# Scheduling edges for the step masks and for the small forget-gate lower-bound chain

A Trainium2 kernel in Tile, reviewed for correctness before it was run.

## The reference

~~~python
import jax, jax.numpy as jnp
from jax import lax
import numpy as np
D_MODEL = 1024
BATCH = 1
SEQ = 256
DEPTH = 2
MEM_LEN = 256
GROUP_WIDTH = D_MODEL // 2
D_MIX = 3 * GROUP_WIDTH
MOBA_HEAD_DIM = 64
MOBA_HEADS = GROUP_WIDTH // MOBA_HEAD_DIM
MOBA_BLOCK = 256
MOBA_TOPK = 3
MOBA_Q_CHUNK = 16
HGRN_HEAD_DIM = 128
HGRN_HEADS = GROUP_WIDTH // HGRN_HEAD_DIM
HGRN_CHUNK = 64
MEM_HEAD_DIM = 128
MEM_HEADS = GROUP_WIDTH // MEM_HEAD_DIM
ROPE_THETA = 500000.0
ROPE_DIM = MOBA_HEAD_DIM // 4
NORM_EPS = 1e-6
IN_COLS = 3 * GROUP_WIDTH + 3 * GROUP_WIDTH + GROUP_WIDTH + D_MIX
kernel_name = "hymba_moba_hgrn2_memxattn_block"
def rms_norm(x, g):
    xf = x.astype(jnp.float32)
    y = xf * lax.rsqrt(jnp.mean(xf * xf, axis=-1, keepdims=True) + NORM_EPS)
    return (y * g.astype(jnp.float32)).astype(x.dtype)
def partial_rope(x, positions):
    half = ROPE_DIM // 2
    inv_freq = ROPE_THETA ** (-jnp.arange(half, dtype=jnp.float32) / half)
    ang = positions.astype(jnp.float32)[..., None] * inv_freq
    cos = jnp.cos(ang)[:, :, None, :]
    sin = jnp.sin(ang)[:, :, None, :]
    xr = x[..., :ROPE_DIM].astype(jnp.float32)
    x1, x2 = xr[..., :half], xr[..., half:]
    rot = jnp.concatenate([x1 * cos - x2 * sin, x2 * cos + x1 * sin], axis=-1).astype(x.dtype)
    return jnp.concatenate([rot, x[..., ROPE_DIM:]], axis=-1)
def moba_attention(q, k, v):
    B, S, H, D = q.shape
    BLK, QC = MOBA_BLOCK, MOBA_Q_CHUNK
    nb = -(-S // BLK)
    pad = nb * BLK - S
    topk = min(MOBA_TOPK, nb)
    kbh = jnp.pad(k, ((0, 0), (0, pad), (0, 0), (0, 0))).reshape(B, nb, BLK, H, D).transpose(0, 3, 1, 2, 4)
    vbh = jnp.pad(v, ((0, 0), (0, pad), (0, 0), (0, 0))).reshape(B, nb, BLK, H, D).transpose(0, 3, 1, 2, 4)
    kmean = jnp.mean(kbh.astype(jnp.float32), axis=3)
    scale = D ** -0.5
    nqc = S // QC
    qch = q.reshape(B, nqc, QC, H, D).transpose(1, 0, 3, 2, 4)
    bi = jnp.arange(B)[:, None, None, None]
    hi = jnp.arange(H)[None, :, None, None]
    blk_ids = jnp.arange(nb)
    def one_chunk(args):
        ci, qi = args
        start = ci * QC
        own = start // BLK
        qpos = start + jnp.arange(QC)
        gate = jnp.einsum('bhqd,bhnd->bhqn', qi.astype(jnp.float32), kmean)
        gate = jnp.where(blk_ids < own, gate, -jnp.inf)
        _, sel = lax.top_k(gate, topk)
        sel_ok = sel < own
        k_sel = kbh[bi, hi, sel]
        v_sel = vbh[bi, hi, sel]
        s_sel = jnp.einsum('bhqd,bhqkld->bhqkl', qi, k_sel).astype(jnp.float32) * scale
        s_sel = jnp.where(sel_ok[..., None], s_sel, -jnp.inf).reshape(B, H, QC, topk * BLK)
        k_own = lax.dynamic_index_in_dim(kbh, own, axis=2, keepdims=False)
        v_own = lax.dynamic_index_in_dim(vbh, own, axis=2, keepdims=False)
        kpos = own * BLK + jnp.arange(BLK)
        s_own = jnp.einsum('bhqd,bhld->bhql', qi, k_own).astype(jnp.float32) * scale
        s_own = jnp.where(kpos[None, :] <= qpos[:, None], s_own, -jnp.inf)
        p = jax.nn.softmax(jnp.concatenate([s_sel, s_own], axis=-1), axis=-1).astype(v.dtype)
        p_sel = p[..., :topk * BLK].reshape(B, H, QC, topk, BLK)
        p_own = p[..., topk * BLK:]
        return (jnp.einsum('bhqkl,bhqkld->bhqd', p_sel, v_sel)
                + jnp.einsum('bhql,bhld->bhqd', p_own, v_own))
    o = lax.map(one_chunk, (jnp.arange(nqc), qch))
    return o.transpose(1, 0, 3, 2, 4).reshape(B, S, H, D)
def hgrn2_chunkwise(q, f_logit, i, lb):
    B, S, H, DK = q.shape
    DV = i.shape[-1]
    C = HGRN_CHUNK
    NC = S // C
    fl = f_logit.astype(jnp.float32)
    qf = jax.nn.silu(q.astype(jnp.float32))
    log_f = jnp.logaddexp(jnp.log(lb), jnp.log1p(-lb) + jax.nn.log_sigmoid(fl))
    kf = (1.0 - lb) * jax.nn.sigmoid(-fl)
    vf = i.astype(jnp.float32)
    def to_chunks(t):
        return t.reshape(B, NC, C, H, t.shape[-1]).transpose(1, 0, 3, 2, 4)
    causal = jnp.tril(jnp.ones((C, C), dtype=bool))
    def step(state, inp):
        qc, lfc, kc, vc = inp
        A = jnp.cumsum(lfc, axis=2)
        diff = A[:, :, :, None, :] - A[:, :, None, :, :]
        decay = jnp.exp(jnp.where(causal[:, :, None], diff, -jnp.inf))
        scores = jnp.einsum('bhtd,bhtsd,bhsd->bhts', qc, decay, kc)
        o = (jnp.einsum('bhts,bhsv->bhtv', scores, vc)
             + jnp.einsum('bhtd,bhdv->bhtv', qc * jnp.exp(A), state))
        A_end = A[:, :, -1:, :]
        state = (jnp.exp(A_end[:, :, 0, :])[..., None] * state
                 + jnp.einsum('bhsd,bhsv->bhdv', kc * jnp.exp(A_end - A), vc))
        return state, o
    s0 = jnp.zeros((B, H, DK, DV), jnp.float32)
    _, o = lax.scan(step, s0, (to_chunks(qf), to_chunks(log_f), to_chunks(kf), to_chunks(vf)))
    return o.transpose(1, 0, 3, 2, 4).reshape(B, S, H, DV)
def memory_attention(q, k, v):
    scale = q.shape[-1] ** -0.5
    s = jnp.einsum('bshd,bmhd->bhsm', q, k).astype(jnp.float32) * scale
    p = jax.nn.softmax(s, axis=-1).astype(v.dtype)
    return jnp.einsum('bhsm,bmhd->bshd', p, v)
def setup_inputs(seed: int = 0) -> dict:
    key = jax.random.key(seed)
    ks = jax.random.split(key, 14)
    f32 = jnp.float32
    def gain(k, shape):
        return 1.0 + 0.02 * jax.random.normal(k, shape, f32)
    return {
        "x": jax.random.normal(ks[0], (BATCH, SEQ, D_MODEL), f32),
        "mem": jax.random.normal(ks[1], (BATCH, MEM_LEN, D_MODEL), f32),
        "positions": jnp.tile(jnp.arange(SEQ, dtype=jnp.int32)[None, :], (BATCH, 1)),
        "norm_g": gain(ks[2], (DEPTH, D_MODEL)),
        "w_in": jax.random.normal(ks[3], (DEPTH, D_MODEL, IN_COLS), f32) * D_MODEL ** -0.5,
        "w_out": jax.random.normal(ks[4], (DEPTH, D_MIX, D_MODEL), f32) * D_MIX ** -0.5,
        "moba_q_norm": gain(ks[5], (DEPTH, MOBA_HEAD_DIM)),
        "moba_k_norm": gain(ks[6], (DEPTH, MOBA_HEAD_DIM)),
        "hgrn_lb_logits": 0.5 * jax.random.normal(ks[7], (DEPTH, GROUP_WIDTH), f32),
        "hgrn_o_norm": gain(ks[8], (DEPTH, HGRN_HEAD_DIM)),
        "mem_norm_g": gain(ks[9], (DEPTH, D_MODEL)),
        "w_mem_kv": jax.random.normal(ks[10], (DEPTH, D_MODEL, 2 * GROUP_WIDTH), f32) * D_MODEL ** -0.5,
        "mem_q_norm": gain(ks[11], (DEPTH, MEM_HEAD_DIM)),
        "mem_k_norm": gain(ks[12], (DEPTH, MEM_HEAD_DIM)),
    }
def reference(x, mem, positions, norm_g, w_in, w_out, moba_q_norm, moba_k_norm, hgrn_lb_logits,
              hgrn_o_norm, mem_norm_g, w_mem_kv, mem_q_norm, mem_k_norm):
    B, S, _ = x.shape
    M = mem.shape[1]
    G = GROUP_WIDTH
    lb_all = jnp.cumsum(jax.nn.softmax(hgrn_lb_logits.astype(jnp.float32), axis=0), axis=0)
    lb_all = lb_all - lb_all[0:1]
    split_points = [G * n for n in range(1, 8)]
    for l in range(DEPTH):
        h = rms_norm(x, norm_g[l])
        proj = h @ w_in[l]
        q_a, k_a, v_a, q_h, f_h, i_h, q_m, z = jnp.split(proj, split_points, axis=-1)
        qa = partial_rope(rms_norm(q_a.reshape(B, S, MOBA_HEADS, MOBA_HEAD_DIM), moba_q_norm[l]), positions)
        ka = partial_rope(rms_norm(k_a.reshape(B, S, MOBA_HEADS, MOBA_HEAD_DIM), moba_k_norm[l]), positions)
        va = v_a.reshape(B, S, MOBA_HEADS, MOBA_HEAD_DIM)
        o_a = moba_attention(qa, ka, va).reshape(B, S, G)
        o_h = hgrn2_chunkwise(q_h.reshape(B, S, HGRN_HEADS, HGRN_HEAD_DIM),
                              f_h.reshape(B, S, HGRN_HEADS, HGRN_HEAD_DIM),
                              i_h.reshape(B, S, HGRN_HEADS, HGRN_HEAD_DIM),
                              lb_all[l].reshape(HGRN_HEADS, HGRN_HEAD_DIM))
        o_h = rms_norm(o_h, hgrn_o_norm[l]).astype(x.dtype).reshape(B, S, G)
        kv_m = rms_norm(mem, mem_norm_g[l]) @ w_mem_kv[l]
        k_m, v_m = jnp.split(kv_m, 2, axis=-1)
        km = rms_norm(k_m.reshape(B, M, MEM_HEADS, MEM_HEAD_DIM), mem_k_norm[l])
        vm = v_m.reshape(B, M, MEM_HEADS, MEM_HEAD_DIM)
        qm = rms_norm(q_m.reshape(B, S, MEM_HEADS, MEM_HEAD_DIM), mem_q_norm[l])
        o_m = memory_attention(qm, km, vm).reshape(B, S, G)
        y = jnp.concatenate([o_a, o_h, o_m], axis=-1) * jax.nn.silu(z)
        x = x + y @ w_out[l]
    return x
_drawn_inputs = setup_inputs
def setup_inputs(seed=0):
    import zlib
    import numpy as np
    out = dict(_drawn_inputs(seed))
    spreads = {}
    factors = {'norm_g': 3.959,
     'moba_q_norm': 8.0,
     'moba_k_norm': 8.0,
     'hgrn_lb_logits': 3.071,
     'hgrn_o_norm': 6.325,
     'mem_norm_g': 8.0,
     'mem_q_norm': 8.0,
     'mem_k_norm': 8.0}
    for name, (base, spread) in spreads.items():
        noise = np.random.default_rng([zlib.crc32(name.encode()), seed]).standard_normal(out[name].shape)
        drawn = base * np.exp(spread * noise) if base else spread * noise
        out[name] = __import__('jax').numpy.asarray(drawn.astype(out[name].dtype))
    for name, factor in factors.items():
        out[name] = (out[name] * factor).astype(out[name].dtype)
    return out
~~~

## The kernel before

This version passed the check below.

Parts that the change does not touch are left out, as marked.

~~~python
import math
from contextlib import ExitStack, nullcontext
from fractions import Fraction
import numpy as np
import concourse.bass as bass
import concourse.tile as tile
from concourse import mybir
from concourse._compat import with_exitstack
from concourse.masks import make_identity
F32 = mybir.dt.float32
F32R = mybir.dt.float32r
BF = mybir.dt.bfloat16
I32 = mybir.dt.int32
U8 = mybir.dt.uint8
AF = mybir.ActivationFunctionType
OP = mybir.AluOpType
AX = mybir.AxisListType
PS = bass.MemoryType.PSUM
D = 1024
S = 256
DEPTH = 2
G = 512
NCOL = 10 * G
DMIX = 3 * G
EPS = 1e-6
THETA = 500000.0
HALF = 8
NEG = -1e30
MAGIC = 1.5 * 2.0 ** 23
QA, KA, VA, QH, FH, IH, QM, ZA, ZH, ZM = range(10)
GR_MEM, GR_NORM, GR_LB, GR_O, GR_MQ, GR_MK = 0, 16, 32, 40, 42, 44
NG = 46
A_, H_, M_ = 0, 1, 2
RAW_BUFS, WH_BUFS, WL_BUFS = 4, 3, 3
DMA_AHEAD, H_AHEAD, L_AHEAD = 5, 3, 2
WARM = 17
KT_ORDER = (4, 5, 6, 7, 0, 1, 2, 3, 8, 9, 10, 11)
@with_exitstack
def hymba_kernel(ctx: ExitStack, tc: tile.TileContext, x, mem, mem_t, positions, w_in, w_out, w_mem_kv,
                 gains, moba_g, out):
    nc = tc.nc
    cst = ctx.enter_context(tc.tile_pool(name="cst", bufs=1))
    sb = ctx.enter_context(tc.tile_pool(name="sb", bufs=1))
    psum = ctx.enter_context(tc.tile_pool(name="psum", bufs=1, space=PS))
    away = ctx.enter_context(tc.tile_pool(name="away", bufs=1, space=bass.MemoryType.DRAM))
    def dram(t, off, ap):
        return bass.AP(tensor=t.tensor, offset=t.offset + off, ap=ap)
    def acc_tile():
        return psum.tile([128, 512], F32, name="acc", tag="acc", bufs=4)
# ... lines 50 to 61 left out
    def side_tile():
        held["sd"] += 1
        assert held["sd"] <= 4
        return psum.tile([128, 512], F32, name="sd", tag="sd", bufs=4)
    def rel(what="sd", n=1):
        held[what] -= n
    def small(name, n):
        return sb.tile([128, n], F32, name=name, tag=name, bufs=2)
    def across(dst, src, n, stage=None, free=None, name=None, q=None, behind=None, pace=(2, 4)):
# ... lines 71 to 75 left out
        blk = sb.tile([128, 4, n * 32], F32, name="blk", tag=tag, bufs=1)
# ... lines 77 to 85 left out
        there = away.tile([4, 32, 4, n * 32], F32, name="there", tag="there", bufs=5)
# ... lines 87 to 111 left out
    N = {}
    def in_turn(*names):
        for a, b in zip(names, names[1:]):
            tc.add_manual_dep(N[b].ins, N[a].ins.name,
# ... lines 116 to 124 left out
    KV = 2 * G
# ... lines 126 to 142 left out
    def load(dst, src):
        tc.keep_in_program_order(nc.sync.dma_start(dst, src))
    def dma_to(n):
        while st["dma"] < min(n, len(chunks)):
            i = st["dma"]
            ap = chunks[i][1]
            raws[i] = sb.tile([128, 1024], F32, name="wr", tag="wr", bufs=RAW_BUFS)
            load(raws[i], ap)
            st["dma"] += 1
    def dma_half(j):
        if j == 0:
            raws[0] = sb.tile([128, 1024], F32, name="wr", tag="wr", bufs=RAW_BUFS)
# ... lines 155 to 158 left out
    def split(h, lo, a):
        T["ACT"] = nc.scalar.copy(h, a)
        T["DVE"] = nc.vector.tensor_tensor(lo, a, h.bitcast(F32), op=OP.subtract)
        for e in ("ACT", "DVE"):
            tc.keep_in_program_order(T[e])
    def behind(e):
        ins = T.pop(e, None)
        return tc.issue_after(ins.ins) if ins is not None else nullcontext()
    def h_to(n):
        while st["h"] < min(n, len(chunks)):
            i = st["h"]
            whs[i] = sb.tile([128, 1024], F32R, name="wh", tag="wh", bufs=WH_BUFS)
            g = chunks[i][2]
            if g is None:
                with behind("ACT"):
                    N["wh", i] = nc.scalar.copy(whs[i], raws[i])
            else:
                for sl in parts(i):
                    with behind("ACT"):
                        N["wh", i] = nc.scalar.activation(whs[i][:, sl], raws[i][:, sl], AF.Copy, scale=gT[:, g:g + 1])
            st["h"] += 1
    def l_to(n):
        while st["l"] < min(n, len(chunks)):
            i = st["l"]
            wls[i] = sb.tile([128, 1024], F32R, name="wl", tag="wl", bufs=WL_BUFS)
# ... lines 184 to 187 left out
            else:
                for sl in parts(i):
# ... lines 190 to 193 left out
                    if i == 0:
                        tc.keep_in_program_order(ins)
                N["wl", i] = ins
            st["l"] += 1
    active = []
    done = set()
    T = {}
# ... lines 201 to 228 left out
    def mm_row(o, a, b, s=True, e=True):
        ins = nc.tensor.matmul(o, lhsT=a, rhs=b, start=s, stop=e)
        tc.keep_in_program_order(ins)
        return ins
    def group_b(th, tl):
# ... lines 234 to 250 left out
    def group_kv(th, tl, km, vm):
        acc = [[acc_tile() for _ in range(2)] for _ in range(2)]
        def part(c, g):
            i = c + c0
            wH, wL = whs[i][:, g * 512:(g + 1) * 512], wls[i][:, g * 512:(g + 1) * 512]
            for t in range(2):
                ts = slice(t * 128, (t + 1) * 128)
                for j, (x, y) in enumerate(((th, wH), (tl, wH), (th, wL))):
                    N["kv", i, g, t, j] = nc.tensor.matmul(acc[g][t], lhsT=x[:, c, ts], rhs=y, start=c == 0 and j == 0,
                                                           stop=c == 7 and j == 2)
# ... lines 261 to 284 left out
    def group_a(thl, each, of=None):
        pair = None
        for h in range(4):
# ... lines 288 to 297 left out
            if h % 2 == 0:
                pair = sb.tile([128, 512], F32, name="as", tag="as", bufs=3)
            spawn(g_sum(of, h, pair[:, (h % 2) * 256:(h % 2) * 256 + 256], acc, each(h - 1, pair) if h % 2 else None))
            slot(True)
    def g_sum(of, h, o, acc, then):
        lo = sb.tile([128, 256], F32, name="al", tag="al", bufs=2)
        N["al", of, h] = nc.scalar.copy(lo, acc[:, 256:])
        N["sum", of, h] = N["sum", h] = T["sum"] = nc.vector.tensor_tensor(o, acc[:, :256], lo, op=OP.add)
        if then is not None:
            yield
            yield from then
    gT = cst.tile([128, NG], F32, name="gT")
    mraw = [sb.tile([128, 4, 256], F32, name=f"mraw{t}", tag=f"hq{t}", bufs=1) for t in range(2)]
    memr = [sb.tile([128, D], F32, name="memr", tag="P", bufs=2) for t in range(2)]
    held["P"] += 2
    xs = sb.tile([128, 2, D], F32, name="xs")
    pos_i = cst.tile([128, 2], I32, name="pos_i")
    mg = cst.tile([128, 2, 2, 64], F32, name="mg")
# ... lines 316 to 339 left out
    zb = cst.tile([128, 256], BF, name="zb")
    nc.vector.memset(zb, 0.0)
    dm = cst.tile([128, 1], F32, name="dm")
# ... lines 343 to 348 left out
    ident = cst.tile([128, 128], F32, name="ident")
    make_identity(nc, ident)
    pw = cst.tile([128, 16], F32, name="pw")
    nc.gpsimd.memset(pw, -0.5)
    invf = (np.float64(THETA) ** (-np.arange(HALF) / HALF)).astype(np.float32)
    fr = cst.tile([128, HALF], F32, name="fr")
    for j in range(HALF):
        nc.gpsimd.memset(fr[:, j:j + 1], float(invf[j]))
    si = cst.tile([128, 1], I32, name="si")
    nc.gpsimd.iota(si, pattern=[[1, 1]], base=0, channel_multiplier=1)
    mTh = sb.tile([128, 8, 256], F32R, name="mTh")
    mTl = sb.tile([128, 8, 256], F32R, name="mTl")
    def m_split(k0, k1):
        src = mraw[k0 // 4][:, k0 % 4:k0 % 4 + k1 - k0]
        if k0 == 0:
            tc.keep_in_program_order(nc.vector.tensor_copy(mTh[:, k0:k1], src))
        else:
            nc.scalar.copy(mTh[:, k0:k1], src)
        ins = nc.vector.tensor_tensor(mTl[:, k0:k1], src, mTh[:, k0:k1].bitcast(F32), op=OP.subtract)
        if k0 < 2:
            tc.keep_in_program_order(ins)
    def g_msplit():
        for k in (2, 4, 6):
# ... lines 372 to 380 left out
    rm = cst.tile([128, 2], F32, name="rm")
    rm2 = cst.tile([128, 2], F32, name="rm2")
    hT = sb.tile([128, 8, 2, 256], F32R, name="hT")
# ... lines 384 to 398 left out
    def g_norm(l):
        yield from take("PTh", "PTl")
        xn = [sb.tile([128, D], F32, name="xn", tag=t, bufs=1) for t in ("PTh", "PTl")]
# ... lines 402 to 414 left out
        for kp in range(4):
            yield from room("sd")
            pt = side_tile()
            for j in range(2):
                k = kp * 2 + j
                for t in range(2):
                    ins = nc.tensor.transpose(pt[:, j * 256 + t * 128:j * 256 + (t + 1) * 128],
                                              xn[t][:, k * 128:(k + 1) * 128], ident)
                    if l == 0:
                        tc.keep_in_program_order(ins)
            for j in range(2):
                k = kp * 2 + j
# ... lines 427 to 437 left out
    def g_norm_far(l):
        yield from take("PTh", "PTl")
        xn = [sb.tile([128, D], F32, name="xn", tag=t, bufs=1) for t in ("PTh", "PTl")]
# ... lines 441 to 446 left out
        for t in range(2):
# ... lines 448 to 451 left out
            if t == 0:
                xT = sb.tile([128, D], F32, name="xT", tag="hq0", bufs=1)
# ... lines 454 to 485 left out
    mk = cst.tile([128, 8, 32], U8, name="mk")
    hSd = cst.tile([128, 8, 32], F32, name="hSd")
    cm = cst.tile([128, 256], F32, name="cm")
    sc8 = cst.tile([128, 2, 2, HALF], F32, name="sc8")
    rtA = cst.tile([128, 2, 2, 2, 64], F32, name="rtA")
    rtB = cst.tile([128, 2, 2, 2, 16], F32, name="rtB")
    gkq = cst.tile([128, 2], F32, name="gkq")
    hST = sb.tile([128, 4, 2, 128], F32, name="hST")
    def g_setup():
        two_pi = []
        rest = Fraction(314159265358979323846264338327950288419716939937510, 10 ** 50) * 2
        for i in range(4):
            q = Fraction(1, 2 ** (9 + 12 * i))
            two_pi.append(float(rest // q * q))
            rest -= rest // q * q
        while "rx0" not in done:
# ... lines 502 to 504 left out
        rt = sb.tile([128, 8, 2 * HALF], F32, name="rt", tag="hX", bufs=1)
# ... lines 506 to 527 left out
        periods(1, 11, 0.0)
        in_turn("rm", "period")
        take(1, 11, 0, 1)
        take(0, 22, 2)
        yield
        periods(2, 0, 0.0)
        take(2, 0, 0, 1)
        while "rk0" not in done:
            yield
        take(1, 11, 2)
        in_turn("rk", "step")
        take(1, 11, 3)
        take(2, 0, 2)
        take(0, 22, 3)
        for q in range(2):
            periods(q, 0, 0.25 * q)
            take(q, 0, 0, 1, 2, dst=rt[:, 6 + q])
            yield
        nc.gpsimd.tensor_scalar(a2[:, 1], a2[:, 1], math.pi / 2, None, op0=OP.add)
        N["angles"] = nc.gpsimd.tensor_scalar(rt[:, 6:8], rt[:, 6:8], 3.1415925, -3.1415925, op0=OP.min, op1=OP.max)
        nc.gpsimd.memset(hST, 0.0)
        nc.gpsimd.memset(cm, 0.0)
        nc.gpsimd.affine_select(cm[:, 128:], cm[:, 128:], pattern=[[-1, 128]], compare_op=OP.is_ge, fill=NEG,
                                base=0, channel_multiplier=1)
        nc.gpsimd.memset(hSd, 0.0)
        d = sb.tile([128, 3, 32], I32, name="ti", tag=f"yl{H_}", bufs=1)
        for q, w in enumerate((1, 2, 8)):
            nc.gpsimd.iota(d[:, q], pattern=[[1, 32 // w], [0, w]], base=0, channel_multiplier=0)
        sp = small("sp", 3)
        xf = sb.tile([128, 3, 32], F32, name="xf", tag=f"yh{H_}", bufs=1)
        for q, w in enumerate((0, 1, 3)):
            j = sp[:, q:q + 1].bitcast(I32)
            nc.vector.tensor_scalar(j, si, 31, w, op0=OP.bitwise_and, op1=OP.logical_shift_right)
            nc.vector.tensor_tensor(d[:, q], d[:, q], j.to_broadcast([128, 32]), op=OP.subtract)
        N["steps"] = nc.gpsimd.tensor_copy(xf, d)
        in_turn("rk", "steps")
        in_turn("angles", "steps")
        while "gated" not in done:
            yield
        N["sin"] = nc.scalar.activation(sc8, a2, AF.Sin)
        in_turn("q gate", ("wh", 19), "sin")
        nc.gpsimd.tensor_scalar(sn, sc8[:, 0], -1.0, None, op0=OP.mult)
        for l in range(DEPTH):
            for q in (1, 0):
                g = mg[:, q, l]
                A = rtA[:, l, q]
                B = rtB[:, l, q]
                def gb(a, n):
                    return g[:, None, a:a + n].to_broadcast([128, 2, n])
                nc.gpsimd.tensor_tensor(A[:, :, 0:8], sc8[:, 1], gb(0, 8), op=OP.mult)
                nc.gpsimd.tensor_tensor(A[:, :, 8:16], sc8[:, 1], gb(8, 8), op=OP.mult)
                N["plain"] = nc.gpsimd.tensor_copy(A[:, :, 16:64], gb(16, 48))
                in_turn("angles", "plain")
                nc.gpsimd.tensor_tensor(B[:, :, 0:8], sn, gb(8, 8), op=OP.mult)
                N["table", l, q] = nc.gpsimd.tensor_tensor(B[:, :, 8:16], sc8[:, 0], gb(0, 8), op=OP.mult)
                if l == 0 and q == 1:
                    for j, (q, least) in enumerate(((0, 0), (0, 1), (1, 1), (1, 2), (1, 3), (2, 1), (2, 2), (2, 3))):
                        N["mask of steps", j] = nc.gpsimd.tensor_scalar(mk[:, j], xf[:, q], float(least), None, op0=OP.is_ge)
                    in_turn(("table", 0, 1), ("mask of steps", 0))
                if l == 0:
                    yield
    setup = g_setup()
    zh = sb.tile([128, 2, 512], F32, name="zh")
    zT = {br: sb.tile([128, 1024], F32, name=f"zT{br}") for br in (A_, M_)}
    for tag, n, bufs in (("PTh", 1792, 1), ("PTl", 1792, 1), ("hX", 512, 1), ("qk", 1024, 1), ("sq", 512, 2),
                         ("vmh", 1024, 1), ("vml", 1024, 1), ("kmh", 1024, 1), ("kml", 1024, 1), ("as", 512, 3),
                         ("al", 256, 2), ("hF", 1024, 1), ("sg", 512, 2), ("ih", 1024, 1),
                         *((f"y{c}{br}", 1024, 1) for br in (H_, A_, M_) for c in "hl"), ("hT1", 512, 1), ("blk", 1536, 1)):
        for _ in range(bufs):
            sb.tile([128, n], F32, name="place", tag=tag, bufs=bufs)
    def heads(t, n):
        return t.rearrange("p (h d) -> p h d", h=n)
    def sumsq(dst, acc, n, of=None, t=0):
        sq = sb.tile([128, 512], F32, name="sq", tag="sq", bufs=2)
        N["sq", of, t] = nc.scalar.activation(sq, acc, AF.Square)
        N["ss", of, t] = nc.vector.tensor_reduce(dst, heads(sq, n), AX.X, OP.add)
    def rsq(name, ss, n, width):
        ms = small(name + "m", n)
        N["ms", name] = nc.vector.tensor_scalar(ms, ss, 1.0 / width, EPS, op0=OP.mult, op1=OP.add)
        r = small(name + "r", n)
        nc.gpsimd.tensor_tensor(r, ms, pw[:, :n], op=OP.pow)
        return r
    def g_km(l, acc):
        ss = small("ssk", 8)
        kn = sb.tile([128, 2, 512], F32, name="kn", tag="qk", bufs=1)
        N["kn", 0] = nc.vector.tensor_copy(kn[:, 0], acc[0])
        N["kn", 1] = nc.scalar.copy(kn[:, 1], acc[1])
        yield
        for t in range(2):
            sumsq(ss[:, t * 4:t * 4 + 4], kn[:, t], 4, "km", t)
        yield
        while "rm" not in done:
            yield
        ms = small("msk", 8)
        for t in range(2):
            N["msk", t] = nc.vector.tensor_scalar(ms[:, t * 4:t * 4 + 4], ss[:, t * 4:t * 4 + 4], rm2[:, t:t + 1], EPS,
                                                  op0=OP.mult, op1=OP.add)
        r = small("rk", 8)
        nc.gpsimd.tensor_tensor(r, ms, pw[:, :8], op=OP.pow)
        for t in range(2):
            ins = nc.gpsimd.tensor_scalar(r[:, t * 4:t * 4 + 4], r[:, t * 4:t * 4 + 4], rm[:, t:t + 1], None, op0=OP.mult)
        N["rk"] = ins
        done.add(f"rk{l}")
        yield 3
        for t in range(2):
            nc.vector.tensor_tensor(heads(kn[:, t], 4), heads(kn[:, t], 4),
                                    r[:, t * 4:t * 4 + 4][:, :, None].to_broadcast([128, 4, 128]), op=OP.mult)
        yield 3
        kmh = sb.tile([128, 1024], F32R, name="kmh", tag="kmh", bufs=1)
        kt = sb.tile([128, 1024], F32, name="kml", tag="kml", bufs=1)
        kml = kt.bitcast(F32R)
        g = gkq[:, l:l + 1]
        yield from across(kt.rearrange("p (q r) -> p q r", q=4), kn.rearrange("p t s -> p (t s)"), 8)
        while f"ih{l}" not in done:
            yield
        yield 5
        tc.keep_in_program_order(nc.scalar.activation(kmh, kt, AF.Copy, scale=g))
        tc.keep_in_program_order(nc.vector.scalar_tensor_tensor(kml, in0=kt, scalar=g, in1=kmh.bitcast(F32),
                                                                op0=OP.mult, op1=OP.subtract))
        T["km"] = kmh, kml
        done.add(f"km{l}")
    def g_vm(l, acc):
        vmh = sb.tile([128, 2, 512], F32R, name="vmh", tag="vmh", bufs=1)
        vml = sb.tile([128, 2, 512], F32R, name="vml", tag="vml", bufs=1)
        while "rm" not in done:
            yield
        for t in range(2):
            N["vmh", t] = nc.scalar.activation(vmh[:, t], acc[t], AF.Copy, scale=rm[:, t:t + 1])
            N["vml", t] = nc.vector.scalar_tensor_tensor(vml[:, t], in0=acc[t], scalar=rm[:, t:t + 1],
                                                         in1=vmh[:, t].bitcast(F32), op0=OP.mult, op1=OP.subtract)
        T["vm"] = vmh, vml
        yield
    lbs = cst.tile([128, 2, 4], F32, name="lbs")
    def g_lb():
        lg = gT[:, GR_LB:GR_LB + 8]
        mx = small("lbm", 4)
        nc.vector.tensor_tensor(mx, lg[:, 0:4], lg[:, 4:8], op=OP.max)
        d = small("lbd", 8)
        for q in range(2):
            nc.vector.tensor_tensor(d[:, q * 4:q * 4 + 4], lg[:, q * 4:q * 4 + 4], mx, op=OP.subtract)
        e = small("lbe", 8)
        N["lbe"] = nc.scalar.activation(e, d, AF.Exp)
        tc.keep_in_program_order(N["lbe"])
        yield
        sm = small("lbs_", 4)
        nc.vector.tensor_tensor(sm, e[:, 0:4], e[:, 4:8], op=OP.add)
        ri = small("lbi", 4)
        nc.vector.reciprocal(ri, sm)
        p = small("lbp", 8)
        for q in range(2):
            nc.vector.tensor_tensor(p[:, q * 4:q * 4 + 4], e[:, q * 4:q * 4 + 4], ri, op=OP.mult)
        c = small("lbc", 4)
        nc.vector.tensor_tensor(c, p[:, 0:4], p[:, 4:8], op=OP.add)
        nc.vector.tensor_tensor(lbs[:, 0], c, p[:, 0:4], op=OP.subtract)
        N["lbs"] = nc.vector.tensor_scalar(lbs[:, 1], lbs[:, 0], -1.0, 1.0, op0=OP.mult, op1=OP.add)
    def g_f(l, h0, acc):
        cs = slice(h0 * 256, h0 * 256 + 512)
        if h0 == 0:
            T["F"] = sb.tile([128, 1024], F32, name="hF", tag="hF", bufs=1)
            T["K"] = sb.tile([128, 1024], F32, name="hK", tag="hq1", bufs=1)
        f, k = T["F"], T["K"]
        nc.scalar.activation(f[:, cs], acc, AF.Sigmoid)
        nc.scalar.activation(k[:, cs], acc, AF.Sigmoid, scale=-1.0)
        yield
        if l > 0:
            for h in (h0, h0 + 1):
                hs = slice(h * 256, h * 256 + 256)
                nc.vector.tensor_scalar(f[:, hs], f[:, hs], lbs[:, 1, h:h + 1], lbs[:, 0, h:h + 1],
                                        op0=OP.mult, op1=OP.add)
                nc.vector.tensor_scalar(k[:, hs], k[:, hs], lbs[:, 1, h:h + 1], None, op0=OP.mult)
    def pairs(a, n):
        return a.rearrange("p (n m) -> p n m", m=n)
    def g_q(l, h0, acc):
        cs = slice(h0 * 256, h0 * 256 + 512)
        if h0 == 0:
            yield from take("PTh", "PTl")
            T["Q"] = sb.tile([128, 512, 3], F32, name="hQ1", tag="PTh", bufs=1)
        sg = sb.tile([128, 512], F32, name="sg", tag="sg", bufs=2)
        N["q gate"] = nc.scalar.activation(sg, acc, AF.Sigmoid)
        if h0 == 2:
            done.add("gated")
        yield
        nc.vector.tensor_tensor(T["Q"][:, h0 * 128:h0 * 128 + 256, 0:2], pairs(acc, 2), pairs(sg, 2), op=OP.mult)
        if h0 == 2:
            spawn(g_hgrn(l))
    def g_ih(l, acc):
        T["ih"] = sb.tile([128, 2, 512], F32, name="ih", tag="ih", bufs=1)
        for t in range(2):
            N["ih", t] = nc.scalar.copy(T["ih"][:, t], acc[t])
        yield 2
        done.add(f"ih{l}")
    def g_va(l, acc):
        T["va"] = sb.tile([128, 2, 512], F32, name="va", tag="hq1", bufs=1)
        for t in range(2):
            N["va", t] = nc.scalar.copy(T["va"][:, t], acc[t])
        yield 2
        done.add(f"va{l}")
    def g_zh(l, acc):
        for t in range(2):
            sg = sb.tile([128, 512], F32, name="sg", tag="sg", bufs=2)
# ... lines 728 to 731 left out
    def g_zt(l, br, h0, acc):
        while f"exps{l}" not in done:
            yield
        sg = sb.tile([128, 512], F32, name="sg", tag="sg", bufs=2)
        with tc.issue_after(T["exp"].ins):
            N["sg", br, h0] = nc.scalar.activation(sg, acc, AF.Sigmoid)
        yield
# ... lines 739 to 741 left out
    def y_tiles(br):
        if f"y{br}" not in T:
            T[f"y{br}"] = [sb.tile([128, 4, 256], F32R, name=f"y{c}{br}", tag=f"y{c}{br}", bufs=1) for c in "hl"]
        return T[f"y{br}"]
    def y_store(l, br, u, po):
        yh, yl = (a.rearrange("p k s -> p (k s)")[:, u * 512:(u + 1) * 512] for a in y_tiles(br))
        ys = sb.tile([128, 512], F32, name="ys", tag="sq", bufs=2)
# ... lines 749 to 768 left out
    def g_hgrn(l):
        Q, K, F = T["Q"], T["K"], T["F"]
# ... lines 771 to 774 left out
        def carry(m, Tm, src, dst=None):
# ... lines 776 to 783 left out
            if m < 64:
                T2 = sb.tile([128, n], F32, name=f"hT{m}", tag=f"hT{m}", bufs=1)
# ... lines 786 to 795 left out
        def keep(g, j, n, lo, hi):
            def part(a):
                return a.rearrange("p a (n m) -> p a n m", m=n)[:, :, :, lo:hi]
            nc.vector.copy_predicated(part(hSd), part(mk[:, j][:, None, :].to_broadcast([128, 8, 32])), g)
        def blocks(q, m):
            b = 8 // m
            return lambda c: q[:, c * b:c * b + b, 1:7].rearrange("p g a i -> p g (a i)") if b > 1 \
                else q[:, c, 1:7].rearrange("p a i -> p (a i)")[:, None, :]
        def keeps(g, m):
            for k, (lo, hi, at) in enumerate(((1, 4, 0), (2, 4, 3), (3, 4, 5))):
                keep(g[:, :, :, at * m:(at + hi - lo) * m], (2 if m == 2 else 5) + k, 4 * m, lo * m, hi * m)
            rel()
# ... lines 808 to 810 left out
        Tm = sb.tile([128, 512], F32, name="hT1", tag="hT1", bufs=1)
        nc.vector.tensor_tensor(Tm, F2[:, :, 0], F2[:, :, 1], op=OP.mult)
        yield 2
        n4 = sb.tile([128, 128, 7, 2], F32, name="hQ2", tag="PTl", bufs=1)
# ... lines 815 to 817 left out
        K1 = sb.tile([128, 1024], F32, name="hK1", tag="yh0", bufs=1)
        nc.scalar.copy(pairs(K1, 2)[:, :, 1], K2[:, :, 1])
        nc.vector.tensor_tensor(pairs(K1, 2)[:, :, 0], K2[:, :, 0], F2[:, :, 1], op=OP.mult)
        for m in (2, 8):
# ... lines 822 to 836 left out
            Tn = sb.tile([128, n], F32, name=f"hT{m}", tag=f"hT{m}", bufs=1)
            N["decay", m] = nc.vector.tensor_tensor(Tn, T4[:, :, 0], T4[:, :, 1], op=OP.mult)
            yield 2
            if m == 2:
                yield from room("P")
                held["P"] += 1
                n4 = sb.tile([128, 32, 7, 8], F32, name="hQ3", tag="P", bufs=2)
                base = sb.tile([128, 1024], F32, name="hK2", tag="hF", bufs=1)
# ... lines 845 to 848 left out
            else:
                n4 = sb.tile([128, 1024], F32, name="hQ", tag="hq0", bufs=1)
                base = sb.tile([128, 1024], F32, name="hK8", tag="hq1", bufs=1)
# ... lines 852 to 864 left out
        other = [sb.tile([128, 1024], F32, name=n, tag=t, bufs=1) for n, t in (("hQb", "PTl"), ("hKb", "PTh"))]
# ... lines 866 to 912 left out
        xc = sb.tile([128, 512], F32, name="hX", tag="hX", bufs=1)
# ... lines 914 to 943 left out
    def g_qk(l, q, acc):
# ... lines 945 to 947 left out
        kr = sb.tile([128, 2, 512], F32, name="kr", tag="qk", bufs=1)
# ... lines 949 to 956 left out
        for t in range(2):
# ... lines 958 to 962 left out
            tm = sb.tile([128, 8, 16], F32, name="tm", tag="tm", bufs=2)
# ... lines 964 to 972 left out
        o = sb.tile([128, 1024], F32, name=tg, tag=(f"yl{M_}", f"yh{M_}")[q], bufs=1)
# ... lines 974 to 992 left out
        if far:
# ... lines 994 to 997 left out
            qT = sb.tile([128, 4, 256], F32, name="qTs", tag=f"yl{A_}", bufs=1)
# ... lines 999 to 1009 left out
    def masked(P, i, t, s, mx):
        c, nk = t * 4 + i, 128 * (t + 1)
        N["mask", t * 4 + i] = nc.vector.tensor_tensor_reduce(out=P[:, i, kc[t]], in0=s, in1=cm[:, 256 - nk:], scale=1.0, scalar=-3e38,
                                       op0=OP.add, op1=OP.max, accum_out=mx[:, c:c + 1])
    def second(u, ps):
# ... lines 1015 to 1020 left out
    def second_masked(u, ps, P, mx):
        for i in range(4):
            pi, e = divmod(i, 2)
            masked(P, i, 1, ps[e][:, pi * 256:(pi + 1) * 256], mx)
        N["first mask", u], N["last mask", u] = N["mask", 4], N["mask", 7]
    def g_moba_unit(l, u, P, mx):
        rq, nr = T["rq"], T["nr"]
# ... lines 1028 to 1033 left out
        for t in range(2):
            for i in range(4):
                c, r = t * 4 + i, t * 8 + 4 * u + i
                N["exp", u, c] = nc.scalar.activation(P[:, i, kc[t]], P[:, i, kc[t]], AF.Exp, bias=nb[:, c:c + 1],
                                                      scale=rq[:, r:r + 1], accum_out=sm[:, c:c + 1])
            yield
# ... lines 1040 to 1048 left out
        PT = sb.tile([128, 4, 384], F32, name="PT", tag=tag, bufs=1)
# ... lines 1050 to 1073 left out
    def g_moba(l):
# ... lines 1075 to 1081 left out
        P = [sb.tile([128, 4, 384], F32, name="P", tag="P", bufs=2) for _ in range(2)]
# ... lines 1083 to 1104 left out
    def g_qm(l, acc):
        ss = small("ssq", 8)
        qm = sb.tile([128, 2, 512], F32, name="qm", tag="qk", bufs=1)
# ... lines 1108 to 1115 left out
        qmh = sb.tile([128, 4, 256], F32R, name="qmh", tag="ih", bufs=1)
        qml = sb.tile([128, 4, 256], F32R, name="qml", tag="hF", bufs=1)
# ... lines 1118 to 1132 left out
    def g_mem_unit(l, u, qm, r, nr):
# ... lines 1134 to 1138 left out
        P = sb.tile([128, 2, 2, 256], F32, name="P", tag=("P", "qk")[u], bufs=2 - u)
# ... lines 1140 to 1159 left out
        for t in range(2):
            for i in range(2):
                c, cr = 2 * t + i, 4 * t + 2 * u + i
                T["exp"] = N["expm", u, c] = nc.scalar.activation(P[:, t, i], ps[t][:, i * 256:(i + 1) * 256], AF.Exp,
                                     bias=nb[:, c:c + 1], scale=r[:, cr:cr + 1], accum_out=sm[:, c:c + 1])
            rel()
# ... lines 1166 to 1177 left out
        blk = sb.tile([128, 4, 256], F32, name="blk", tag=("ih", "kml")[u], bufs=1)
# ... lines 1179 to 1182 left out
        if u:
# ... lines 1184 to 1186 left out
            theres = [away.tile([4, 32, 4, 256], F32, name="there", tag="there", bufs=5) for _ in range(2)]
            last = T[f"turned1{l}moved"]
            for (b, d), there in zip(pairs, theres):
                with tc.issue_after(last.ins):
                    last = nc.gpsimd.dma_start(there.rearrange("q j c r -> (q j) c r"), b)
                yield
            for (b, d), there in zip(pairs, theres):
                for c in (0, 2, 1, 3):
                    with tc.issue_after(last.ins):
                        last = nc.gpsimd.dma_start(d[c * 32:c * 32 + 32], there[:, :, c].rearrange("q j r -> j q r"))
                yield
            done.add(f"memmoved{l}")
        while f"memmoved{l}" not in done:
            yield
        yield from reach(l, (51, 52)[u])
        PT = [sb.tile([128, 1024], F32R, name="mP", tag=n, bufs=1) for n in (("hF", "kmh"), ("ih", "kml"))[u]]
        split(PT[0], PT[1], flat)
        cols = [a.rearrange("p (q t n b s) -> p n b t q s", q=4, t=2, n=2, b=2) for a in PT]
        if u == 0:
            rel("P")
        yield from reach(l, (53, 55)[u])
        yield from room("sd")
        po = side_tile()
        for i in range(2):
            hs = slice((2 * u + i) * 128, (2 * u + i + 1) * 128)
            for b in range(2):
                for x, y in passes:
                    (mm if i or b or (x, y) != passes[0] else mm_row)(
                        po[:, i * 256:(i + 1) * 256].rearrange("p (t q s) -> p t q s", t=2, q=4),
                        vm[x][:, b, hs], cols[y][:, i, b], b == 0 and (x, y) == passes[0], b == 1 and (x, y) == passes[2])
        T["held"] = True
        while f"z{M_}{l}" not in done:
            yield
        y_store(l, M_, u, po)
    def order_of_attention(l):
        c = 60 * l
        w = lambda k, i: (k, c + i)
        in_turn(w("wl", 21), ("pairs", 2))
        in_turn(w("wl", 22), ("decay", 2))
        in_turn(w("wl", 23), ("third", 8))
        in_turn(w("wl", 24), ("fourth", 8))
        in_turn(w("wl", 25), ("later", 8))
        in_turn(w("wl", 25), ("across", f"k{l}"), w("wl", 26))
        in_turn(w("wl", 26), ("decay", 8))
        in_turn(w("wh", 22), ("even", 8))
        in_turn(("ih", 0), w("wh", 26), ("ih", 1), "far even", w("wh", 27), "far odd")
        in_turn("far K", w("wl", 27))
        in_turn("row", ("mm", c + 26, 1, 0))
        in_turn(w("wl", 28), w("wl", 29), ("rope", 0), ("rope", 1), ("across", f"q{l}"), w("wl", 30), "carry Q",
                "carry K", ("ss", "qk", 0), ("ss", "qk", 1), w("wl", 31))
        for i in range(10):
            in_turn(w("wh", 28), w("wh", 29), ("hST", i))
        for p in ("mm", "mm l", "mm r"):
            for t in range(4):
                in_turn("score", (p, c + 34, t // 2, t % 2))
        in_turn(w("wl", 37), w("wl", 38), ("across", f"turned0{l}"))
        for h in range(4):
            in_turn(("mm", c + 37, 1, 1), ("qm turn", 1, h))
        in_turn(("last mask", 0), ("nba", 0), ("first mask", 1), ("last mask", 1), ("nba", 1), w("wl", 36), ("ria", 0),
                *(("scale", 0, i) for i in range(5)), ("ss", "h", 0), *(("scale", 0, i) for i in range(5, 8)),
                ("ss", "h", 1), w("wl", 37), ("across", f"turned0{l}"), ("ms", "hg"), ("ss", "qm", 0),
                ("ss", "qm", 1), w("wl", 39), ("qml", 0), ("ms", "qm"), *(("zh", i) for i in range(8)), ("ria", 1),
                w("wl", 40), ("across", f"zh{l}"), ("qml", 1), *(("scale", 1, i) for i in range(8)), w("wl", 41),
                ("across", f"turned1{l}"), ("mxm", 0, 0), w("wl", 42), ("mxm", 1, 0), w("wl", 43))
        in_turn(*(("exp", 0, i) for i in range(5)), w("wh", 36), *(("exp", 0, i) for i in range(5, 8)),
                ("sq", "h", 0), ("sq", "h", 1), w("wh", 37), ("qm", 0), ("sq", "qm", 0), w("wh", 38), ("qm", 1),
                ("sq", "qm", 1), w("wh", 39), ("qmh", 0), *(("exp", 1, i) for i in range(8)), w("wh", 40), ("qmh", 1),
                w("wh", 41), ("va", 0), w("wh", 42), ("va", 1), w("wh", 43))
    def order_of_norm(l):
        c = 60 * l
        puts = lambda p, t, ks: [(p, t, k) for k in ks]
        in_turn(*puts("put high", 1, range(8)), ("wh", c + 7), *puts("put high", 0, range(8)), ("wh", c + 8))
        in_turn(*puts("put low", 1, range(4)), ("wl", c + 6), *puts("put low", 1, range(4, 8)), ("wl", c + 7),
                *puts("put low", 0, range(8)), ("wl", c + 8))
        in_turn(("xn", 0), ("across", f"x{l}"), ("ms", "x", 1), ("wl", c + 1), ("wl", c + 2), ("xn", 1), ("wl", c + 3))
    def order_of_forget(l):
        c = 60 * l
        w = lambda k, i: (k, c + i)
        in_turn(("put low", 0, 7), w("wl", 8), w("wl", 9), ("kn", 0), ("vml", 0), w("wl", 10), ("vml", 1), ("ss", "km", 0),
                ("ss", "km", 1), w("wl", 11), ("msk", 0), ("sum", None, 0), ("msk", 1), w("wl", 12), ("sum", None, 1),
                w("wl", 13))
        in_turn(("put high", 0, 7), w("wh", 8), w("wh", 9), ("kn", 1), ("vmh", 0), w("wh", 10), ("vmh", 1),
                ("sq", "km", 0), ("sq", "km", 1), w("wh", 11), ("al", None, 0), w("wh", 12), ("al", None, 1), w("wh", 13))
    def order_of_memory(l):
        c = 60 * l
        w = lambda k, i: (k, c + i)
        unit = lambda k, u: [(k, u, i) for i in range(4)]
        in_turn(w("wl", 43), ("sum", A_, 0), ("mxm", 0, 1), ("mxm", 1, 1), w("wl", 44), ("sum", A_, 1), ("nbm", 0),
                w("wl", 45), ("sum", A_, 2), ("nbm", 1), w("wl", 46), ("rim", 0), *unit("scalem", 0), ("sum", A_, 3),
                ("turn", 0), ("rim", 1), *unit("scalem", 1), w("wl", 47))
        in_turn(w("wh", 43), ("al", A_, 0), w("wh", 44), ("al", A_, 1), w("wh", 45), ("al", A_, 2), w("wh", 46),
                *unit("expm", 0), ("al", A_, 3), *unit("expm", 1), w("wh", 47), ("al", M_, 0), ("al", M_, 1),
                w("wh", 48), ("yh", 0), w("wh", 49), ("sg", A_, 0))
    def w_out_phase(l):
        acc = [[acc_tile() for _ in range(2)] for _ in range(2)]
        order = KT_ORDER
        nk = len(order)
        last = l == DEPTH - 1
        def part(i, n, kt, t, cols=(0, 1), o=0, w=512, pinned=False, to=None, js=(0, 1, 2)):
            br, k = divmod(kt, 4)
            yh, yl = (a[:, k, t * 128:(t + 1) * 128] for a in T[f"y{br}"])
            for c in cols:
                cs = slice(c * 512 + o, c * 512 + o + w)
                a = acc[t][c][:, o:o + w] if to is None else to[:, :w]
                for j in js:
                    y, wt = ((yh, whs[i]), (yh, wls[i]), (yl, whs[i]))[j]
                    ins = nc.tensor.matmul(a, lhsT=y, rhs=wt[:, cs], start=n == (0 if to is None else nk - 2) and j == 0,
                                           stop=n == nk - 1 and j == 2)
                    if pinned or T.pop("held", False):
                        tc.keep_in_program_order(ins)
        def fin():
            i = st["c"]
            st["c"] += 1
            del whs[i], wls[i], raws[i]
        for n in range(2):
# ... lines 1302 to 1313 left out
        in_turn(("wl", first - 1), ("sum", 0), ("sum", 1), ("wl", first), ("yl", 0), ("wl", first + 1), ("gate", A_, 0),
                ("sum", 2), ("sum", 3), ("yl", 1), ("gate", A_, 2), ("turn", 1), ("gate", M_, 0), ("wl", first + 2))
        in_turn(("sg", A_, 0), ("al", M_, 2), ("al", M_, 3), ("yh", 1), ("sg", A_, 2), ("sg", M_, 0), ("wh", first + 2))
        for n in range(2, nk - 2):
            need(f"y{order[n]}_{l}")
# ... lines 1319 to 1324 left out
        in_turn(("wl", first + 2), ("gate", M_, 2), ("wl", first + 3), ("ys", A_, 0), ("yl", A_, 0), ("wl", first + 4),
                ("ys", A_, 1), ("yl", A_, 1), ("wl", first + 5))
        in_turn(("wh", first + 3), ("yh", A_, 0), ("wh", first + 4), ("yh", A_, 1), ("wh", first + 5))
        def put(t, c0, c1):
            xv = xs[:, t, c0:c1]
# ... lines 1330 to 1382 left out
def kernel(**inputs):
# ... lines 1384 to 1409 left out
    for name, a in laid.items():
        a = np.ascontiguousarray(a)
        arrays[f"in_{name}_dram"] = a
        args.append(nc.dram_tensor(f"in_{name}_dram", a.shape, mybir.dt.from_np(a.dtype), kind="ExternalInput").ap())
    args.append(nc.dram_tensor("out_0_dram", (1, S, D), F32, kind="ExternalOutput").ap())
# ... lines 1415 to 1419 left out
~~~

## The change

The lower-bound softmax for the HGRN gates needs one small Exp on the Scalar engine, and its result is first used in layer 1. Instead of fixing that Exp where it is traced, the change places it between weight split 35 and the first MoBA exponential of layer 0, beside the other Exp work. The Vector tail of the chain must finish before low split 36. All eight step masks, not only the first, are now ordered after the first rope table on GpSimd, and the mask loop gets its own index name.

~~~diff
--- before.py
+++ after.py
@@ -580,11 +580,11 @@
                 in_turn("angles", "plain")
                 nc.gpsimd.tensor_tensor(B[:, :, 0:8], sn, gb(8, 8), op=OP.mult)
                 N["table", l, q] = nc.gpsimd.tensor_tensor(B[:, :, 8:16], sc8[:, 0], gb(0, 8), op=OP.mult)
                 if l == 0 and q == 1:
-                    for j, (q, least) in enumerate(((0, 0), (0, 1), (1, 1), (1, 2), (1, 3), (2, 1), (2, 2), (2, 3))):
-                        N["mask of steps", j] = nc.gpsimd.tensor_scalar(mk[:, j], xf[:, q], float(least), None, op0=OP.is_ge)
-                    in_turn(("table", 0, 1), ("mask of steps", 0))
+                    for j, (w, least) in enumerate(((0, 0), (0, 1), (1, 1), (1, 2), (1, 3), (2, 1), (2, 2), (2, 3))):
+                        N["mask of steps", j] = nc.gpsimd.tensor_scalar(mk[:, j], xf[:, w], float(least), None, op0=OP.is_ge)
+                        in_turn(("table", 0, 1), ("mask of steps", j))
                 if l == 0:
                     yield
     setup = g_setup()
     zh = sb.tile([128, 2, 512], F32, name="zh")
@@ -666,9 +666,8 @@
         for q in range(2):
             nc.vector.tensor_tensor(d[:, q * 4:q * 4 + 4], lg[:, q * 4:q * 4 + 4], mx, op=OP.subtract)
         e = small("lbe", 8)
         N["lbe"] = nc.scalar.activation(e, d, AF.Exp)
-        tc.keep_in_program_order(N["lbe"])
         yield
         sm = small("lbs_", 4)
         nc.vector.tensor_tensor(sm, e[:, 0:4], e[:, 4:8], op=OP.add)
         ri = small("lbi", 4)
@@ -1241,8 +1240,11 @@
                 in_turn("score", (p, c + 34, t // 2, t % 2))
         in_turn(w("wl", 37), w("wl", 38), ("across", f"turned0{l}"))
         for h in range(4):
             in_turn(("mm", c + 37, 1, 1), ("qm turn", 1, h))
+        if not l:
+            in_turn(w("wh", 35), "lbe", ("exp", 0, 0))
+            in_turn("lbs", w("wl", 36))
         in_turn(("last mask", 0), ("nba", 0), ("first mask", 1), ("last mask", 1), ("nba", 1), w("wl", 36), ("ria", 0),
                 *(("scale", 0, i) for i in range(5)), ("ss", "h", 0), *(("scale", 0, i) for i in range(5, 8)),
                 ("ss", "h", 1), w("wl", 37), ("across", f"turned0{l}"), ("ms", "hg"), ("ss", "qm", 0),
                 ("ss", "qm", 1), w("wl", 39), ("qml", 0), ("ms", "qm"), *(("zh", i) for i in range(8)), ("ria", 1),
~~~

## The check

The check is the build for the chip, then a run in the instruction-level simulator with its race detector on. The run must end, and the outputs must be finite and agree with the reference within bounds. The ways it can end:

A. it passes
B. a data race: two accesses to the same memory (SBUF, PSUM or DRAM) that nothing orders, a PSUM bank conflict among them
C. a semaphore race: a wait that different increments can meet, or an increment or clear that is not ordered with a wait and can change what the wait sees
D. deadlock or hang: instructions wait on each other for ever, whether the build finds the cycle, the simulator stops, or the run times out
E. NaN or inf turns up in an output or on the way
F. wrong values: finite, but they differ from the reference by more than the check allows
G. a read of memory that was never written or still holds another tile's data, or an access out of bounds
H. the build refuses the kernel: no space, an operand or instruction that the hardware rules do not allow, or a check of the builder such as low-precision accumulation
I. the chip stops the program with an error

## The review, before the run

The change alters no operand value, shape, tile or buffer count. It moves ordering edges and renames a loop variable. The risks are a cycle among edges, a missing key in `N`, and a lost ordering that something relied on.

**Loop rename.** The old inner loop overwrote `q` and left it at 2. After it come only an `in_turn` that does not use `q` and `yield`, and the outer `for q in (1, 0)` rebinds `q`. `N["table", l, q]` is stored before the inner loop, and `gb` closes over `g`. `xf[:, w]` takes w in 0..2, inside `[128, 3, 32]`. `mk[:, j]` takes j in 0..7, inside `[128, 8, 32]`. The earlier `w` loops in `g_setup` have finished. Safe.

**Mask edges.** Each `("mask of steps", j)` exists when its `in_turn` runs, because it is assigned on the line above. Table (0,1) and all masks run on GpSimd, and the masks are traced after the table, so these edges point forward. Mask 0 already waited for the table, which waits for Sin, the q gate and `("wh", 19)`. Masks 1 to 7 now wait for the same instruction. `xf` holds tag `yh1` a little longer; that tag's visible later user is the HGRN output, which needs the masks anyway. `copy_predicated` reads `mk` through a tracked dependency.

**Lower-bound data flow.** `mx` and `d` come from `gT`, `lbe` reads `d`, then `sm`, `ri`, `p`, `c` and `lbs` follow. Tile tracks every one of these, and removing `keep_in_program_order(N["lbe"])` removes none of them. The tiles are `small` tags with two slots each; `g_lb` uses each tag once, so a long-lived `d` blocks nobody. `lbs` lives in `cst`. Its visible reader is `g_f` under `if l > 0`, far after chunk 36 of layer 0, and that read is tracked too.

**Cycle test.** The new edges are `wh 35 → lbe → exp(0,0)` on Scalar and `lbs → wl 36` on Vector. Existing edges give `exp(0,0) … exp(0,4) → wh 36`, and `wl 36` needs `wh 36`. So `wl 36` already came after `exp(0,0)`, and the new chain `lbe → sm → … → lbs → wl 36` runs the same way. Nothing in the `lbs` chain needs `wl 36`, a later weight chunk, PSUM or an attention result. `wh 35` depends on its raw tile and on the slot freed by chunk 32 (`WH_BUFS` = 3), not on attention exponentials. The Vector order `nba 1 → wl 36` does not point back to `lbs`.

**Engines.** Each new pair sits on one engine: the `wh` copy or activation, `lbe` and `exp` on Scalar; `lbs` and the `wl` subtraction on Vector. No pair shares data, so an issue-order edge is sufficient and needs no cross-engine semaphore.

**Names.** `order_of_attention` uses keys up to chunk 43 and unlayered keys such as `("exp", 0, i)`, so the layer 0 call comes after that work is traced and before layer 1 overwrites it. `if not l` keeps the edges out of layer 1, where the edge in front of `lbe` would point backwards.

**Numerics.** The same Exp runs on the same input; only its time moves. The operand `d` is at most 0, so no overflow can arise. No uninitialised read appears.

**Least trust.** The spawn of `g_lb` is not shown. If it ran to its end only after `order_of_attention(0)`, `N["lbs"]` would be missing and the build would stop. If a hidden `in_turn` already placed `lbe` or `lbs` before an early chunk, the new edges would close a cycle. The result is not needed until layer 1 and its input is the gains tile, so an early spawn is natural. No visible line gives a contrary edge.

A 0.85, B 0.01, C 0.01, D 0.06, E 0.01, F 0.01, G 0.01, H 0.04, I 0.00

Forecast: A.

## The result

The version passed the check.

## An earlier try

An earlier version of this change deadlocked:

~~~text
DeadlockException: Deadlock detected!
Tile wr_1490 (needed by I-1491, InstDMACopy from kernel.py::144) is waiting for a slot of tag 'wr' (without tag= or offset=, a tile's tag is its name) of pool 'sb' (bufs=4); all of that tag's slots are held by wr_1337, wr_1359, wr_1384, wr_1443.
If the tiles on a line above must be live at the same time, raise bufs= for their tag or give some of them another tag.
  line 1418, in kernel: with tile.TileContext(nc, schedule_with_timeline_sim=True) as tc:
~~~

From that version to this one:

~~~diff
--- before.py
+++ after.py
@@ -661,19 +661,18 @@
     def g_lb():
         lg = gT[:, GR_LB:GR_LB + 8]
         mx = small("lbm", 4)
         nc.vector.tensor_tensor(mx, lg[:, 0:4], lg[:, 4:8], op=OP.max)
         d = small("lbd", 8)
         for q in range(2):
             nc.vector.tensor_tensor(d[:, q * 4:q * 4 + 4], lg[:, q * 4:q * 4 + 4], mx, op=OP.subtract)
         e = small("lbe", 8)
         N["lbe"] = nc.scalar.activation(e, d, AF.Exp)
-        tc.keep_in_program_order(N["lbe"])
         yield
         sm = small("lbs_", 4)
         nc.vector.tensor_tensor(sm, e[:, 0:4], e[:, 4:8], op=OP.add)
         ri = small("lbi", 4)
         nc.vector.reciprocal(ri, sm)
         p = small("lbp", 8)
         for q in range(2):
             nc.vector.tensor_tensor(p[:, q * 4:q * 4 + 4], e[:, q * 4:q * 4 + 4], ri, op=OP.mult)
         c = small("lbc", 4)
@@ -1237,19 +1236,19 @@
         for i in range(10):
             in_turn(w("wh", 28), w("wh", 29), ("hST", i))
         for p in ("mm", "mm l", "mm r"):
             for t in range(4):
                 in_turn("score", (p, c + 34, t // 2, t % 2))
         in_turn(w("wl", 37), w("wl", 38), ("across", f"turned0{l}"))
         for h in range(4):
             in_turn(("mm", c + 37, 1, 1), ("qm turn", 1, h))
         if not l:
-            in_turn("lbe", ("exp", 0, 0))
+            in_turn(w("wh", 35), "lbe", ("exp", 0, 0))
             in_turn("lbs", w("wl", 36))
         in_turn(("last mask", 0), ("nba", 0), ("first mask", 1), ("last mask", 1), ("nba", 1), w("wl", 36), ("ria", 0),
                 *(("scale", 0, i) for i in range(5)), ("ss", "h", 0), *(("scale", 0, i) for i in range(5, 8)),
                 ("ss", "h", 1), w("wl", 37), ("across", f"turned0{l}"), ("ms", "hg"), ("ss", "qm", 0),
                 ("ss", "qm", 1), w("wl", 39), ("qml", 0), ("ms", "qm"), *(("zh", i) for i in range(8)), ("ria", 1),
                 w("wl", 40), ("across", f"zh{l}"), ("qml", 1), *(("scale", 1, i) for i in range(8)), w("wl", 41),
                 ("across", f"turned1{l}"), ("mxm", 0, 0), w("wl", 42), ("mxm", 1, 0), w("wl", 43))
         in_turn(*(("exp", 0, i) for i in range(5)), w("wh", 36), *(("exp", 0, i) for i in range(5, 8)),
                 ("sq", "h", 0), ("sq", "h", 1), w("wh", 37), ("qm", 0), ("sq", "qm", 0), w("wh", 38), ("qm", 1),
~~~

## Which parts matter

Each of these was run through the same check:

- the change without its part at lines 584 to 586 (from `for j, (q, least) in enumerate(((0, 0), (0, 1), (1, 1), (1, 2), (1, 3)`) of the kernel before: passed the check
- the change without its part at lines 670 to 670 (from `tc.keep_in_program_order(N["lbe"])`) of the kernel before: deadlocked ("DeadlockException: Deadlock detected! / Tile wr_1490 (needed by I-1491, InstDMACopy from kernel.py::144) is waiting for a slot of tag 'wr' (without tag= or offset=, a tile's tag is its name) of pool 'sb' (bufs=4); all of that tag's slots are held by wr_1337, wr_1359, wr_1384, wr_1443. / If the tiles on a line above must be live at the same time, raise bufs= for their tag or give some of them another tag.")
- the change without its part at lines 1245 to 1245 (from `in_turn(("last mask", 0), ("nba", 0), ("first mask", 1), ("last mask",`) of the kernel before: passed the check

## Why

The version holds because the edges around the lower-bound chain were added together with the removal of the pin on its Exp. The runs separate the two:

- Pin kept, no new edges around the chain (the kernel before): passed.
- Pin removed, no new edges around the chain: passed.
- Pin kept, `in_turn("lbe", ("exp", 0, 0))` and `in_turn("lbs", w("wl", 36))` (the earlier try): deadlocked.
- Pin kept, with `w("wh", 35)` in front of `"lbe"` as well: deadlocked with the same tile names.
- Pin removed, all three edges: passed.

So neither the pin nor the edges fail alone; together they do. Adding `w("wh", 35)` does not cure it. The edges are also not needed for the check.

**The deadlock in code order.** The holders `wr_1337`, `wr_1359`, `wr_1384` and `wr_1443` carry lower numbers than the waiter `wr_1490`. The waiting DMA is I-1491, the number right after its tile, as `dma_to` creates a raw tile and then calls `load`. The holders therefore come earlier in the code, and the later load waits for one of the four `RAW_BUFS` slots.

A raw tile cannot be released before its high split has read it: `N["wh", i] = nc.scalar.copy(whs[i], raws[i])`, or the scaled form. The order list puts `("exp", 0, 0)` to `("exp", 0, 4)` before `w("wh", 36)`. The new edge puts `lbe` before `("exp", 0, 0)`. So raw tile 36 stays held until `lbe` has run, and `lbs → wl 36` ties the low split of that chunk to the same chain.

With the pin, `lbe` must also keep its place in program order on Scalar. The weight loads that `dma_to` makes through `load` are kept in program order too, but on `nc.sync`: `tc.keep_in_program_order(nc.sync.dma_start(dst, src))`, the line that the message names. If `lbe` is kept behind `wh 36`, which follows the exponentials, or behind another Scalar instruction that follows them, the circle closes. That is the likeliest reading.

**Without the pin.** As far as the code is shown, `lbe` needs only `d`, which comes from `gT`, and the edge from `wh 35`. The tail `sm`, `ri`, `p`, `c`, `lbs` needs only that chain. Nothing shown leads from there to chunk 36 or later, so `wh 35 → lbe → exp(0,0)` and `lbs → wl 36` run forward.

**Values.** No operand changed in the chain. The read of `lbs` in `g_f` stands under `if l > 0` and is a tracked data dependency, so the Exp may move without changing results.

**Layer guard.** `if not l` matters. With c = 60 the list would ask `lbe` to follow `("wh", 95)`, while layer 0's `wl 36` already waits for `lbs`; through the slots of the weight tiles that should close a circle (not run).

**Masks.** Each `("mask of steps", j)` is stored one line before its `in_turn`, after the table on the same engine. The change without this part also passed, so the mask edges and the rename decide nothing here.

**Not settled.** The spawn of `g_lb` and the exact reach of `keep_in_program_order` are not visible. The runs do not show which of the two edges closes the circle with the pin, or through which other instruction. The holders are not tied to chunks by a count. Pin removed with `w("wh", 35)` alone left out: not run.

## On a chip

No run on a chip is shown. The small Vector chain from `sm` to `lbs` reads each result soon after it is written, and the Trainium skill's "VectorE: DVE Perf Modes" says program order on that engine does not make such a read safe; the kernel rests there on the waits Tile generates, which the simulator's race detector accepted.

## The review in hindsight

The forecast was right. The step that decided it was the cycle test: it placed `exp(0,0) … exp(0,4) → wh 36` beside the new edges and found that the chain needs nothing from chunk 36 or later.

One gap is real. The review said of the removed `tc.keep_in_program_order(N["lbe"])` that it "removes none of them", meaning the data dependencies, and that was right. It never asked what the pin would do next to the new edges. The run with the pin put back deadlocked, so this removal is what lets the edges stand. On the likeliest reading, the sentence "Nothing in the `lbs` chain needs `wl 36`, a later weight chunk" would not hold with the pin in place.

The remark that "an early spawn is natural" was an assumption. The deadlock of the earlier try, which added no edge in front of `lbe`, speaks against a pin that held `lbe` ahead of the loads in question, though the spawn itself is left out. What could be read was that the weight splits `wh` run on Scalar too, so a pinned `lbe` may be kept behind one that follows the exponentials, such as `wh 36`.

## What to carry to other kernels

When an instruction gets new order edges, list every order it already obeys, pins to program order included, and test the union for a circle. Follow the circle through tile slots as well: an edge in front of a tile's reader keeps its slot held, and a later load of that tag may be pinned ahead of the very instruction awaited, if both are on one engine. When a pin is dropped and edges are added in one change, test each half without the other; here the edges passed only without the pin.
